# A change to a kernel

A Trainium2 kernel in Tile for eight cores. Each change is traced through the code before it is run; then its result is given, and at the end why.

## The inputs

From the reference program:

~~~python
D_MODEL = 2048
BATCH = 1
SEQ = 256
DEPTH = 1
N_MIXERS = 2
N_A_LAYERS = (DEPTH + N_MIXERS - 1) // N_MIXERS
N_B_LAYERS = DEPTH // N_MIXERS
HGRN_EXPAND = 128
HGRN_HEADS = D_MODEL // HGRN_EXPAND
HGRN_KEY_DIM = HGRN_HEADS * HGRN_EXPAND
HGRN_HEAD_V = D_MODEL // HGRN_HEADS
CHUNK = 64
CONV_WIDTH = 3
FFN_DIM = 5632
EPS = 1e-6
kernel_name = "bidir_hgrn2_shortconv_convffn_hybrid"
_drawn_inputs = setup_float32
def setup_float32(seed: int = 0) -> dict:
    key = jax.random.key(0)
    ks = jax.random.split(key, 16)
    D, K, F = D_MODEL, HGRN_KEY_DIM, FFN_DIM
    nrm = lambda k, shape, scale: jax.random.normal(k, shape, jnp.float32) * scale
    return {
        "x": nrm(ks[0], (BATCH, SEQ, D), 1.0),
        "hgrn_w_in": nrm(ks[1], (N_A_LAYERS, D, 3 * K + 2 * D), D ** -0.5),
        "hgrn_w_out": nrm(ks[2], (N_A_LAYERS, D, D), D ** -0.5),
        "hgrn_gnorm": 1.0 + nrm(ks[3], (N_A_LAYERS, HGRN_HEAD_V), 0.02),
        "hgrn_lower_bounds": nrm(ks[4], (2, N_A_LAYERS, K), 1.0),
        "sconv_w_in": nrm(ks[5], (N_B_LAYERS, D, 3 * D), D ** -0.5),
        "sconv_w_conv": nrm(ks[6], (N_B_LAYERS, CONV_WIDTH, D), CONV_WIDTH ** -0.5),
        "sconv_w_out": nrm(ks[7], (N_B_LAYERS, D, D), D ** -0.5),
        "ffn_w_in": nrm(ks[8], (DEPTH, D, 2 * F), D ** -0.5),
        "ffn_w_conv": nrm(ks[9], (DEPTH, CONV_WIDTH, 2 * F), CONV_WIDTH ** -0.5),
        "ffn_w_out": nrm(ks[10], (DEPTH, F, D), F ** -0.5),
        "norm_pre_mix": 1.0 + nrm(ks[11], (DEPTH, D), 0.02),
        "norm_post_mix": 1.0 + nrm(ks[12], (DEPTH, D), 0.02),
        "norm_pre_ffn": 1.0 + nrm(ks[13], (DEPTH, D), 0.02),
        "norm_post_ffn": 1.0 + nrm(ks[14], (DEPTH, D), 0.02),
    }
def setup_float32(seed=0):
    import zlib
    import numpy as np
    out = dict(_drawn_inputs(seed))
    spreads = {}
    factors = {'hgrn_gnorm': 3.392, 'norm_post_mix': 3.532, 'norm_pre_ffn': 3.352, 'norm_post_ffn': 4.829}
    for name, (base, spread) in spreads.items():
        noise = np.random.default_rng([zlib.crc32(name.encode()), seed]).standard_normal(out[name].shape)
        drawn = base * np.exp(spread * noise) if base else spread * noise
        out[name] = __import__('jax').numpy.asarray(drawn.astype(out[name].dtype))
    for name, factor in factors.items():
        out[name] = (out[name] * factor).astype(out[name].dtype)
    return out
def setup_inputs():
    return {k: jnp.asarray(v).astype(jnp.bfloat16) for k, v in setup_float32(0).items()}
~~~

## The kernel

This version passes the check below. Parts that the changes do not touch are left out, as marked.

~~~python
import dataclasses
import ml_dtypes
import numpy as np
import concourse.bass as bass
import concourse.tile as tile
from concourse import mybir
BF = mybir.dt.bfloat16
F32 = mybir.dt.float32
AF = mybir.ActivationFunctionType
ALU = mybir.AluOpType
AX = mybir.AxisListType
GROUPS = [list(range(8))]
D = 2048
SEQ = 256
FFN = 5632
FL = FFN // 8
EPS = 1e-6
BIG = 1e19
HALVES = ((0, 129), (129, 127))
NJ = (65, 64)
LEVELS = ((0, 0), (1, 1), (2, 2), (3, 3), (5, 4), (6, 5), (7, 6))
NWARM = 7
HOLDS = ((), (19,), (21,))
def input_shard_spec():
    cores = ("core_a", "core_b", "hbm")
    return {
        "hgrn_w_out": (None, None, cores),
        "ffn_w_out": (None, None, cores),
        "norm_post_mix": (None, cores),
        "norm_post_ffn": (None, cores),
    }
def _segment_table():
    t = np.arange(128)
    out = np.zeros((128, 9, 128), np.float32)
    def fill(slot, h, parity):
        for col in range(128):
            blk = col // h
            lo, hi = blk * h, blk * h + h
            odd = (blk % 2) if parity is None else parity
            out[(t >= lo) & (t <= col) if odd else (t > col) & (t < hi), slot, col] = 1.0
    for slot, lvl in LEVELS:
        fill(slot, 1 << lvl, None)
# ... lines 43 to 63 left out
def _parity_table():
    p = np.zeros((8, 128, 2), np.float32)
    for r in range(8):
        p[r, :, 0] = r % 2
        p[r, :, 1] = 1 - r % 2
    return p
def kernel(tc: tile.TileContext, ins: dict, outs: list) -> None:
# ... lines 71 to 84 left out
    with (
        tc.tile_pool(name="const", bufs=1) as cst,
        tc.tile_pool(name="keep", bufs=1) as kp,
        tc.psum_pool(name="banks", bufs=1) as pp,
    ):
        turns = {}
        def bank(b, shape, dt, name):
            if not isinstance(b, int):
                turns[b] = turns.get(b, -1) + 1
                b = b[turns[b] % len(b)]
            return pp.tile(shape, dt, name=name, tag=f"bank{b}")
        TR, DB, ZB = (6, 7), (4, 5, 1), (3, 0, 4, 5, 1, 2)
        ident = cst.tile([128, 128], BF, name="ident")
        rowsA = cst.tile([16, 128], BF, name="rowsA")
        rowsB = cst.tile([21, 128], BF, name="rowsB")
        rowsC = cst.tile([6, FL], BF, name="rowsC")
        segt = cst.tile([128, 2, 9, 128], BF, name="segt")
        mskt = cst.tile([128, 5 * 32 + 256], BF, name="mskt")
        nwb = cst.tile([128, 256], BF, name="nwb")
        par = cst.tile([128, 2], F32, name="par")
        epst = cst.tile([128, 1], F32, name="epst")
        mean1 = cst.tile([128, 1], BF, name="mean1")
        mean2 = cst.tile([128, 1], BF, name="mean2")
        onesb = cst.tile([128, 128], BF, name="onesb")
        onesf = cst.tile([128, 128], F32, name="onesf")
        zero = cst.tile([128, 512], BF, name="zero")
        colsA = cst.tile([128, 16], F32, name="colsA")
        colsB = cst.tile([128, 21], F32, name="colsB")
        w12 = cst.tile([128, 2], F32, name="w12")
        cols2 = cst.tile([128, 7, 6], F32, name="cols2")
        colsm = cst.tile([128, 3], F32, name="colsm")
        xo = kp.tile([128, 2, 256], BF, name="xo")
        xT = kp.tile([128, 16, SEQ], BF, name="xT")
        xoT = kp.tile([128, 2, SEQ], BF, name="xoT")
        wO1 = kp.tile([128, 16, 256], BF, name="wO1")
        wFA = kp.tile([128, 16, 2, 384], BF, name="wFA")
        wFB = kp.tile([128, 16, 2, 320], BF, name="wFB")
        wFm = kp.tile([128, 16, 2, 64], BF, name="wFm")
        wG = kp.tile([128, 8, 5, 256], BF, name="wG")
        wG2 = kp.tile([128, 4, 256], BF, name="wG2")
        malls = [kp.tile([128, 2, 8, (T + 1) // 2 * 2], BF, name=f"mall{hf}") for hf, (_, T) in enumerate(HALVES)]
        stalls = [kp.tile([128, 8, 8], F32, name=f"stall{hf}") for hf in range(2)]
        msts = [kp.tile([128, 2, 4], F32, name=f"mst{hf}") for hf in range(2)]
        mms = [kp.tile([128, 2, (T + 1) // 2 * 2], BF, name=f"mm{hf}") for hf, (_, T) in enumerate(HALVES)]
        sps = [kp.tile([128, 2, 4, T], BF, name=f"sp{hf}") for hf, (_, T) in enumerate(HALVES)]
        yall = [kp.tile([128, 8, SEQ], BF, name="yall0")] + [kp.tile([128, 8, n], BF, name=f"yall1{i}") for i, n in enumerate((130, 128))]
        def rsqrt(dst, src, scale=1.0):
            nc.scalar.activation(dst, src, AF.Ln, scale=scale, bias=epst[0 : src.shape[0], :])
            return nc.scalar.activation(dst, dst, AF.Exp, scale=-0.5)
        xv = x2d.rearrange("(g p) d -> p g d", p=128)
        wv = w_in.rearrange("(c p) (s n) -> p c s n", p=128, s=5)
        def stat_mm(pst, hf, ct, ks, first):
            t0, T = HALVES[hf]
            nj = NJ[hf]
            for j in range(2):
                lo = 0 if j == 0 else T - nj
                for k in ks:
                    nc.tensor.matmul(pst[0:nj, j, k : k + 1], sps[hf][:, ct, k, lo : lo + nj], (mean2 if k == 1 else mean1)[:], start=first and j + k == 0, stop=ct == 1, skip_group_check=True)
        def ffw(c, j):
            if j < 10:
                w, k = (wFA, j % 5) if j % 5 < 3 else (wFB, j % 5 - 3)
                return w[:, c, j // 5, k * 128 : k * 128 + 128]
            return wFm[:, c].rearrange("p s n -> p (s n)")
        def pair(jj):
            return (jj, jj + 5) if jj < 5 else (10,)
        T0 = HALVES[0][1]
        pbs, bs = [], [kp.tile([128, 2, T0], F32, name="b0")]
        def input_term(k, cs):
            for c in cs:
                if c == 0:
                    pbs.append(bank(4, [128, 2, 136], F32, f"pb{k}"))
                for i, j in enumerate(pair(k)):
                    nc.tensor.matmul(pbs[k][:, i, 0:T0], ffw(c, j), xT[:, c, 0:T0], start=c + i == 0, stop=c == 15, skip_group_check=True)
            if c == 15:
                nc.scalar.copy(bs[k][:], pbs[k][:, :, 0:T0])
        with tc.tile_pool(name="stage1", bufs=1) as s1:
            E = [[s1.tile([128, 3, n, 256], BF, name=f"E{i}{p}") for p, n in enumerate((4, 5))] for i in range(2)]
            wA = s1.tile([128, 16, 2, 256], BF, name="wA")
            wB = s1.tile([128, 16, 256], BF, name="wB")
            wC = s1.tile([128, 16, 2, 256], BF, name="wC")
            wCf = wC[:].rearrange("p c s n -> p (c s n)").rearrange("p (a g n) -> p a g n", a=2, g=2)
            xr = [wCf[:, 0, g, :] for g in range(2)]
            def load_x(eng, lo, n):
                eng.dma_start(wCf[:, 0, :, lo * 256 : (lo + n) * 256], xv[:, :, lo * 256 : (lo + n) * 256])
            def load_w(dst, s, i):
                nc.sync.dma_start(dst, wv[:, 4 * i : 4 * i + 4, s, bass.ds(pid * 256, 256)])
            nc.vector.memset(zero[:], 0.0)
            load_x(nc.scalar, 0, 1)
            load_x(nc.scalar, 1, 1)
            load_x(nc.scalar, 2, 2)
            tc.keep_in_program_order(nc.scalar.preload_act_table_set("natural_log_exp_and_others"))
            nc.sync.dma_start(rowsA[:], ins["norm_pre_mix"][0].rearrange("(c p) -> c p", p=128))
            nc.sync.dma_start(ident[:], idn_c[:, :])
            pid = nc.sync.partition_id()
            for i in range(4):
                for s in range(2):
                    load_w(wA[:, 4 * i : 4 * i + 4, s], 1 + s, i)
                if i < 2:
                    load_x(nc.sync, 2 * i + 4, 2)
            nc.sync.dma_start(segt[:, 0], seg_c[:, :].rearrange("p (b c) -> p b c", b=9))
            for i in range(4):
                load_w(wB[:, 4 * i : 4 * i + 4], 0, i)
            nc.sync.dma_start(xo[:], xv[:, :, bass.ds(pid * 256, 256)])
            nc.sync.dma_start(mskt[:], msk_c[:, :])
            def hold(i, ins):
                tc.add_manual_dep(wfd[i].ins, ins.ins.name, sync_edge, reason="exchange first")
            nc.gpsimd.memset(epst[:], EPS)
            for m in mms + msts:
                nc.gpsimd.memset(m[:], 0.0)
            nc.gpsimd.memset(mean1[:], 1.0 / D)
            nc.gpsimd.memset(mean2[:], 2.0 / D)
            nc.gpsimd.memset(onesb[:], 1.0)
            nc.gpsimd.memset(onesf[:], 1.0)
            pidg = nc.gpsimd.partition_id()
            nc.gpsimd.dma_start(rowsB[0:16, :], ins["norm_pre_ffn"][0].rearrange("(c p) -> c p", p=128))
            nc.gpsimd.dma_start(rowsB[16:18, :], ins["norm_post_mix"][0].rearrange("(c p) -> c p", p=128))
            nc.gpsimd.dma_start(rowsB[18:20, :], ins["norm_pre_ffn"][0].rearrange("(c p) -> c p", p=128)[bass.ds(pidg * 2, 2), :])
            nc.gpsimd.dma_start(rowsB[20:21, :], ins["hgrn_gnorm"][:, :])
            nc.gpsimd.dma_start(rowsC[:], f_cv.rearrange("t (s n) -> (t s) n", s=2)[:, bass.ds(pidg * FL, FL)])
            nc.gpsimd.dma_start(nwb[:], ins["norm_post_ffn"][0].partition_broadcast(128))
            nc.gpsimd.dma_start(par[:], par_c[bass.ds(pidg, 1), :, :].rearrange("o p k -> (o p) k"))
            def pick(ap, h, odd):
                return ap.rearrange("p d (b two h) -> p d b two h", two=2, h=h)[:, :, :, odd, :]
            for slot, lvl in LEVELS + ((4, 7), (8, 7)):
                h = 1 << lvl
                for odd in range(2):
# ... lines 211 to 214 left out
                    else:
                        a, b, c = (pick(v, h, odd)[:, 0] for v in (segt[:, 1, slot : slot + 1], segt[:, 0, slot : slot + 1], ident[:].unsqueeze(1)))
                    nc.gpsimd.tensor_tensor(a, b, c, ALU.subtract if odd else add)
            xw0 = s1.tile([128, 16, SEQ], BF, name="xw0")
            junk = s1.tile([128, 128], BF, name="junk")
            ssq0 = cst.tile([128, 2], F32, name="ssq0")
            r0 = cst.tile([128, 2], F32, name="r0")
            nr0 = cst.tile([128, 2], F32, name="nr0")
            wAf = wA[:].rearrange("p c s n -> p (c s n)")
            wBf = wB[:].rearrange("p c n -> p (c n)")
            L = wAf[:, 0:1024].rearrange("p (g n) -> p g n", g=2)
            kr = wAf[:, 1024:2048].rearrange("p (g n) -> p g n", g=2)
            scr = wAf[:, 2048:8192].bitcast(F32)
            qr = s1.tile([128, 2, 256], BF, name="qr")
            vs = wBf[:, 0:512].rearrange("p (g n) -> p g n", g=2)
            Gt = wBf[:, 512:1024].rearrange("p (g n) -> p g n", g=2)
            S = [s1.tile([128, 3, 256], BF, name=f"S{i}") for i in range(2)]
            kd = s1.tile([128, 2, 256], BF, name="kd")
            AT = wBf[:, 1024:2048].rearrange("p (a b c) -> p a b c", a=2, b=2)
            spread = [s1.tile([128, 2, 4, 32], BF, name=f"spread{i}") for i in range(2)]
            comp = s1.tile([128, 2, 2, 32], BF, name="comp")
            yr = [s1.tile([128, 2, 128], BF, name=f"yr{i}") for i in range(2)]
            ysb = [s1.tile([128, SEQ], BF, name=f"ysb{i}") for i in range(2)]
            with tc.tile_pool(name="tmp", bufs=2) as tp:
                pw = bank(0, [128, 512], F32, "pw")
                for i in range(NWARM):
                    nc.tensor.matmul(pw[:], zero[:, 0:128], zero[:], start=True, stop=True)
                pr = bank(TR, [128, 16], BF, "pr")
                nc.tensor.transpose(pr[:], rowsA[:], ident[0:16, 0:16])
                nc.vector.tensor_copy(colsA[:], pr[:])
                for c2 in range(8):
                    pt = bank(TR, [128, 2, 256], BF, "pt")
                    for cc in range(2):
                        for g in range(2):
# ... lines 249 to 251 left out
                    for cc in range(2):
                        c = 2 * c2 + cc
                        nc.vector.tensor_scalar(xw0[:, c, :], xT[:, c, :], colsA[:, c : c + 1], None, mult)
                pr1 = bank(TR, [128, 22], BF, "pr1")
                nc.tensor.transpose(pr1[:, 0:21], rowsB[:], ident[0:21, 0:21])
                nc.vector.tensor_copy(colsB[:], pr1[:, 0:21])
# ... lines 258 to 262 left out
                for i in range(4):
                    nc.sync.dma_start(wO1[:, 4 * i : 4 * i + 4], w_out.rearrange("(c p) n -> p c n", p=128)[:, 4 * i : 4 * i + 4])
                fv = f_in.rearrange("(c p) (s n) -> p c s n", p=128, s=2)
                wfd = []
                for w, off, n in ((wFA, 0, 384), (wFB, 384, 320)):
                    for i in range(16):
                        wfd.append(nc.sync.dma_start(w[:, i], fv[:, i, :, bass.ds(pid * FL + off, n)]))
                for r in range(8):
                    wfd.append(nc.sync.dma_start(wG[:, r], f_out[r * FL : r * FL + 640, :].rearrange("(j p) n -> p j n", p=128)))
                for i in range(2):
                    wfd.append(nc.sync.dma_start(wG2[64 * i : 64 * i + 64], f_out.rearrange("(r a q) n -> a q r n", a=2, q=FL)[i, 640:704]))
                for i in range(16, len(wfd)):
                    tc.add_manual_dep(wfd[i].ins, wfd[i - 4 if i < 32 else i - 3].ins.name, sync_edge, reason="short queue")
# ... lines 276 to 284 left out
                es = {}
                def proj(dst, w, lo, hi):
                    for i in range(lo, hi):
                        c, g = i // 2, i % 2
                        nc.tensor.matmul(dst[:, g, :], xw0[:, c, g * 128 : g * 128 + 128], w(c), start=i == 0, stop=c == 15, skip_group_check=True)
                def work():
# ... lines 291 to 293 left out
                    for hd in range(2):
                        for g in range(2):
                            if g == 0 or hd:
                                pv = bank(((2, 2), (1, 2))[hd][g], [128, 2, 128], F32, f"pv{hd}{g}")
                            for c in range(16):
                                nc.tensor.matmul(pv[:, g, :], xw0[:, c, g * 128 : g * 128 + 128], wC[:, c, 0, hd * 128 : hd * 128 + 128], start=c == 0 and (g == 0 or hd == 1), stop=c == 15, skip_group_check=True)
                                if c == 15:
                                    vs_ready.append((hd, g, pv))
                                yield 1
                vs_ready = []
                def scaled_v():
                    for hd, g, pv in vs_ready:
                        nc.scalar.mul(vs[:, g, hd * 128 : hd * 128 + 128], pv[:, g, :], r0[:, g : g + 1])
                    vs_ready.clear()
                left = [128]
                def fill(n, it=[]):
                    n = max(0, min(n, left[0]))
                    left[0] -= n
                    if not it:
                        it.append(work())
                    while n > 0:
                        n -= next(it[0])
                def silu_a(key, ps):
                    for g in range(2):
                        k = 2048 + 256 * (2 * "qg".index(key) + g)
                        e = scr[:, k : k + 256]
                        es[key, g] = e
                        nc.scalar.activation(e, ps[:, g, :], AF.Exp, scale=nr0[:, g : g + 1])
                        nc.vector.tensor_scalar(e, e, BIG, 1.0, ALU.min, add)
                def silu_b(key):
                    for g in range(2):
                        nc.scalar.activation(es[key, g], es[key, g], AF.Ln)
                def silu_c(key, ps, dst):
                    for g in range(2):
                        nc.scalar.activation(es[key, g], es[key, g], AF.Exp, scale=-1.0)
                        nc.vector.scalar_tensor_tensor(dst[:, g, :], ps[:, g, :], r0[:, g : g + 1], es[key, g], mult, mult)
                def Ev(hd, slot):
                    return E[hd][slot > 3][:, :, slot - 4 * (slot > 3), :]
                def decay(hd, i):
                    part, d, g = i // 4, i // 2 % 2, i % 2
                    lo = 4 * part + (g if part else 0)
                    pd = bank(DB, [128, 4, 128], F32, "pd")
                    nc.tensor.matmul(pd[:], L[:, g, d * 256 + hd * 128 : d * 256 + hd * 128 + 128], segt[:, d, lo : lo + 4, :], start=True, stop=True)
                    nc.scalar.activation(E[hd][lo > 3][:, 2 - 2 * d, lo - 4 * (lo > 3) : lo + 4 - 4 * (lo > 3), g * 128 : g * 128 + 128], pd[:], AF.Exp, scale=-1.0)
                def keys(hd):
                    pk = bank(TR, [128, 2, 256], BF, "pk")
                    for d in range(2):
                        for g in range(2):
                            nc.tensor.transpose(pk[:, 1 - d, g * 128 : g * 128 + 128], kr[:, g, d * 256 + hd * 128 : d * 256 + hd * 128 + 128], ident[:])
                    nc.vector.tensor_copy(S[hd][:, 0:3:2, :], pk[:])
                    nc.gpsimd.tensor_add(kd[:, hd, :], S[hd][:, 0, :], S[hd][:, 2, :])
                def queries(hd):
                    pqt = bank(TR, [128, 256], BF, "pqt")
                    for g in range(2):
                        nc.tensor.transpose(pqt[:, g * 128 : g * 128 + 128], qr[:, g, hd * 128 : hd * 128 + 128], ident[:])
                    nc.vector.tensor_copy(S[hd][:, 1, :], pqt[:])
                def fold(hd, part):
                    for slot, lvl in LEVELS[0:4] if part == 0 else LEVELS[4:]:
                        h = 1 << lvl
                        eng = nc.gpsimd if slot in (6, 7) else nc.vector
                        for odd in range(2):
                            o = slice(odd, odd + 2) if h < 32 else slice(0, 3, 2)
                            eng.tensor_mul(pick(Ev(hd, slot)[:, o, :], h, odd), pick(Ev(hd, slot)[:, 0:3:2, :], h, odd), pick(S[hd][:, 1 - odd : 3 - odd, :], h, odd))
                    if part:
                        for slot, odd in ((4, 0), (8, 1)):
                            c = odd * 128
                            nc.vector.tensor_mul(Ev(hd, slot)[:, 0:3:2, c : c + 128], Ev(hd, slot)[:, 0:3:2, c : c + 128], S[hd][:, 1 - odd : 3 - odd, c : c + 128])
# ... lines 361 to 373 left out
                def near_sum(hd, pc):
                    prod = tp.tile([128, 2, 5, 32], BF, name="prod", tag="prod")
                    nc.vector.tensor_mul(prod[:], pc[:], mskt[:, 0:160].rearrange("p (l t) -> p l t", t=32).unsqueeze(1).to_broadcast([128, 2, 5, 32]))
                    with nc.allow_low_precision("masked terms, one per row"):
                        nc.vector.tensor_reduce(comp[:, hd], prod[:].rearrange("p g l t -> p g t l"), AX.X, add)
                    nc.vector.tensor_mul(spread[hd][:], comp[:, hd].unsqueeze(2).to_broadcast([128, 2, 4, 32]), mskt[:, 288:416].rearrange("p (j t) -> p j t", j=4).unsqueeze(1).to_broadcast([128, 2, 4, 32]))
                def far(hd):
# ... lines 381 to 386 left out
                    for slot, h in ((7, 64), (6, 32)):
                        for g in range(2):
                            for lo in range(0, 128, 2 * h):
                                hi = lo + h
                                o = g * 128
                                nc.tensor.matmul(pa[lo:hi, g, o + hi : o + hi + h], Ev(hd, slot)[:, 2, o + lo : o + hi], Ev(hd, slot)[:, 2, o + hi : o + hi + h], start=True, stop=True, skip_group_check=True, tile_position=(0, lo))
                                nc.tensor.matmul(pa[hi : hi + h, g, o + lo : o + hi], Ev(hd, slot)[:, 0, o + hi : o + hi + h], Ev(hd, slot)[:, 0, o + lo : o + hi], start=True, stop=True, skip_group_check=True, tile_position=(0, hi))
                    return pa
                def far_sum(hd, pa):
                    paf = pa[:].rearrange("p a b -> p (a b)")
                    af = AT[:, hd].rearrange("p a b -> p (a b)")
                    nc.scalar.copy(af[:, 128:384], paf[:, 128:384])
                    ad = af.rearrange("p (a b) -> p a b", b=128)[:, 0:4:3, :]
                    pd_ = paf.rearrange("p (a b) -> p a b", b=128)[:, 0:4:3, :]
                    nc.vector.tensor_mul(ad, pd_, mskt[:, 160:288].unsqueeze(1).to_broadcast([128, 2, 128]))
                    nc.vector.tensor_add(ad, ad, spread[hd][:].rearrange("p g j t -> p g (j t)"))
                def heads_out(hd, sg):
                    for g in range(2):
                        nc.tensor.matmul(po[hd][:, g, :], AT[:, hd, sg, g * 128 : g * 128 + 128], vs[:, sg, hd * 128 : hd * 128 + 128], start=g + sg == 0, stop=sg == 1, skip_group_check=True)
                def head_scale(hd):
                    so = tp.tile([128, 2], F32, name="so", tag="so")
                    for g in range(2):
                        nc.scalar.activation(junk[:, 0:128], po[hd][:, g, :], AF.Square, scale=128**-0.5, accum_out=so[:, g : g + 1])
                    rsqrt(so[:], so[:])
                    for g in range(2):
                        nc.vector.scalar_tensor_tensor(yr[hd][:, g, :], po[hd][:, g, :], so[:, g : g + 1], Gt[:, g, hd * 128 : hd * 128 + 128], mult, mult)
                def turned(hd):
                    py = bank(TR, [128, 2, 128], BF, "py")
                    for g in range(2):
                        nc.tensor.transpose(py[:, g, :], yr[hd][:, g, :], ident[:])
                    return py
                def send_y(hd, py):
                    yi = nc.vector.tensor_scalar(ysb[hd][:], py[:].rearrange("p a b -> p (a b)"), colsB[:, 20:21], None, mult)
                    for i in HOLDS[hd]:
                        hold(i, yi)
                    for i, (lo, n) in enumerate(((0, 130), (128, 128)) if hd else ((0, SEQ),)):
                        ya = yall[hd + i][:]
                        with tc.collective(replica_groups=GROUPS, shared_outs=[ya], sems=1, stream=f"y{hd}{i}") as cc:
                            inc = cc.remote_dma_broadcast_einops(ya, ysb[hd][:, lo : lo + n], remote_sem=cc.sems[0], repeat="R p t -> S p R t")
                            cc.wait_inc(cc.sems[0], inc, acquire=[ya])
                ET = mybir.EngineType
                with tc.manual_schedule(engines={ET.PE, ET.Activation, ET.DVE}):
# ... lines 429 to 442 left out
                    proj(pq, wq, 0, 12)
                    pxo = bank(TR, [128, 2, 256], BF, "pxo")
                    for ct in range(2):
                        for g in range(2):
# ... lines 447 to 477 left out
                    for hf, (t0, T) in enumerate(HALVES):
                        nc.gpsimd.tensor_mul(sps[hf][:, :, 3, :], xoT[:, :, t0 : t0 + T], xoT[:, :, t0 : t0 + T])
                    fill(64 - 128 + left[0])
                    silu_a("g", pg)
# ... lines 482 to 494 left out
                    for g in range(2):
                        nc.gpsimd.tensor_mul(Gt[:, g, :], Gt[:, g, :], es["g", g])
                    fill(12)
                    po = [bank(5 * hd, [128, 2, 128], F32, "po") for hd in range(2)]
# ... lines 499 to 517 left out
        with (
            tc.tile_pool(name="stage2", bufs=1) as s2,
            tc.tile_pool(name="tmp2", bufs=2) as tp,
        ):
            x1o = s2.tile([128, 2, SEQ], BF, name="x1o")
            z = s2.tile([128, 11, SEQ + 2], BF, name="z")
            acts, aalls = [], []
            for hf, (t0, T) in enumerate(HALVES):
                acts.append(s2.tile([128, 6, 128], BF, name=f"act{hf}"))
                aalls.append(s2.tile([128, 8, 6, 128], BF, name=f"aall{hf}"))
            if True:
                mws = [s2.tile([128, 2, T], BF, name=f"mw{hf}") for hf, (_, T) in enumerate(HALVES)]
                pms = [[bank(((1, 2), (3, 0))[hf][ct], [128, 136], F32, f"pm{hf}") for ct in range(2)] for hf in range(2)]
                def mview(hf):
                    return malls[hf][:, :, :, 0 : HALVES[hf][1]].rearrange("p h r t -> p r h t")
                def warm(n):
                    pw = bank(TR, [128, 512], F32, "pw")
                    for i in range(n):
                        nc.tensor.matmul(pw[:], zero[:, 0:128], zero[:], start=True, stop=True)
                def wout(head, hf, ct):
                    t0, T = HALVES[hf]
                    ya, lo = (yall[1 + hf], hf) if head else (yall[0], t0)
                    for r in range(8):
                        nc.tensor.matmul(pms[hf][ct][:, 0:T], wO1[:, 2 * r + head, ct * 128 : ct * 128 + 128], ya[:, r, lo : lo + T], start=head + r == 0, stop=head == 1 and r == 7, skip_group_check=True)
                def payload(hf, ct):
                    T = HALVES[hf][1]
                    msg = mms[hf][:, ct, 0:T]
                    if ct == 0:
                        nc.vector.tensor_scalar(msg, pms[hf][ct][:, 0:T], w12[:, ct : ct + 1], None, mult)
                    else:
                        nc.scalar.mul(msg, pms[hf][ct][:, 0:T], w12[:, ct : ct + 1])
                def send_m(hf, ct, n):
                    mm, mall = mms[hf][:, ct : ct + n], malls[hf][:, ct : ct + n]
                    with tc.collective(replica_groups=GROUPS, shared_outs=[mall], sems=1, stream=f"m{hf}{ct}") as cc:
                        inc = cc.remote_dma_broadcast_einops(mall, mm, remote_sem=cc.sems[0], repeat="R p c t -> S p c R t")
                        cc.wait_inc(cc.sems[0], inc, acquire=[mall])
                def post(hf):
                    t0, T = HALVES[hf]
                    sp, mw = sps[hf], mws[hf]
                    for ct in (1, 0):
                        wp = colsB[:, 16 + ct : 17 + ct]
                        if ct == 0:
                            nc.vector.tensor_scalar(mw[:, ct, :], pms[hf][ct][:, 0:T], wp, None, mult)
                        else:
                            nc.scalar.mul(mw[:, ct, :], pms[hf][ct][:, 0:T], wp)
                        nc.scalar.activation(sp[:, ct, 0, :], pms[hf][ct][:, 0:T], AF.Square)
                    for ct in range(2):
                        nc.vector.tensor_mul(sp[:, ct, 2, :], mw[:, ct, :], mw[:, ct, :])
                        nc.vector.tensor_mul(sp[:, ct, 1, :], mw[:, ct, :], xoT[:, ct, t0 : t0 + T])
                def share(hf):
                    nj = NJ[hf]
                    mst = msts[hf]
                    pst = bank(TR, [128, 2, 4], F32, "pst")
                    for ct in range(2):
                        stat_mm(pst, hf, ct, range(4), ct == 0)
                    nc.vector.tensor_copy(mst[0:nj], pst[0:nj])
                    with tc.collective(replica_groups=GROUPS, shared_outs=[stalls[hf][:]], sems=1, stream=f"s{hf}") as cc:
                        inc = cc.remote_dma_broadcast_einops(stalls[hf][:], mst[:].rearrange("p j k -> p (j k)"), remote_sem=cc.sems[0], repeat="R p t -> S p R t")
                        cc.wait_inc(cc.sems[0], inc, acquire=[stalls[hf][:]])
                h2s, r2s = [], []
                st_, rr_, dg1_, dg2_, r1b_ = [], [], [], [], []
                for hf, (t0, T) in enumerate(HALVES):
                    st_.append(s2.tile([65, 2, 4], F32, name=f"st{hf}"))
                    rr_.append(s2.tile([65, 2, 2], F32, name=f"rr{hf}"))
                    dg1_.append(s2.tile([65, 2, 65], BF, name=f"dg1{hf}"))
                    dg2_.append(s2.tile([65, 2, 65], F32, name=f"dg2{hf}"))
                    r1b_.append(s2.tile([128, T], BF, name=f"r1b{hf}"))
                    r2s.append(s2.tile([128, T], F32, name=f"r2{hf}"))
                    h2s.append(s2.tile([128, 16, T], BF, name=f"h2{hf}"))
                def norm_a(hf):
                    t0, T = HALVES[hf]
                    nj = NJ[hf]
                    st, rr, dg1 = st_[hf], rr_[hf], dg1_[hf]
                    ri = nc.vector.tensor_reduce(st[0:nj].rearrange("p j k -> p (j k)"), stalls[hf][0:nj].rearrange("p r k -> p k r"), AX.X, add)
                    if hf == 0:
                        for i in HOLDS[2]:
                            hold(i, ri)
                    rsqrt(rr[0:nj, 0, :], st[0:nj, :, 0])
                def norm_a2(hf):
                    t0, T = HALVES[hf]
                    nj = NJ[hf]
                    st, rr, dg1 = st_[hf], rr_[hf], dg1_[hf]
                    q1, q2 = rr[0:nj, 0, :], rr[0:nj, 1, :]
                    idb = ident[0:nj, 0:nj].unsqueeze(1).to_broadcast([nj, 2, nj])
                    nc.vector.tensor_mul(dg1[0:nj, :, 0:nj], idb, q1.unsqueeze(2).to_broadcast([nj, 2, nj]))
                    pb = bank(TR, [128, T], F32, "pb")
                    for j in range(2):
                        lo = 0 if j == 0 else T - nj
                        nc.tensor.matmul(pb[:, lo : lo + nj], onesb[0:nj, :], dg1[0:nj, j, 0:nj], start=True, stop=True, skip_group_check=True)
                    nc.vector.tensor_mul(q2, st[0:nj, :, 2], q1)
                    nc.vector.tensor_add(q2, q2, st[0:nj, :, 1])
                    nc.vector.tensor_mul(q2, q2, q1)
                    nc.vector.tensor_add(q2, q2, st[0:nj, :, 3])
                    rsqrt(q2, q2)
                    nc.vector.tensor_copy(r1b_[hf][:], pb[:])
                def piece(hf, r, n):
                    t0, T = HALVES[hf]
                    hv = h2s[hf][:, 2 * r : 2 * r + 2 * n, :]
                    nc.vector.tensor_mul(hv.rearrange("p (r h) t -> p r h t", h=2), mview(hf)[:, r : r + n], r1b_[hf][:].unsqueeze(1).unsqueeze(1).to_broadcast([128, n, 2, T]))
                    nc.vector.tensor_add(hv, hv, xT[:, 2 * r : 2 * r + 2 * n, t0 : t0 + T])
                def resid(hf):
                    t0, T = HALVES[hf]
                    nc.gpsimd.tensor_mul(x1o[:, :, t0 : t0 + T], mws[hf][:], r1b_[hf][:].unsqueeze(1).to_broadcast([128, 2, T]))
                    nc.gpsimd.tensor_add(x1o[:, :, t0 : t0 + T], x1o[:, :, t0 : t0 + T], xoT[:, :, t0 : t0 + T])
                def norm_c(hf):
                    t0, T = HALVES[hf]
                    nj = NJ[hf]
                    rr, dg2 = rr_[hf], dg2_[hf]
                    idb = ident[0:nj, 0:nj].unsqueeze(1).to_broadcast([nj, 2, nj])
                    nc.vector.tensor_mul(dg2[0:nj, :, 0:nj], idb, rr[0:nj, 1, :].unsqueeze(2).to_broadcast([nj, 2, nj]))
                    pb = bank(TR, [128, T], F32, "pb")
                    for j in range(2):
                        lo = 0 if j == 0 else T - nj
                        nc.tensor.matmul(pb[:, lo : lo + nj], onesf[0:nj, :], dg2[0:nj, j, 0:nj], start=True, stop=True, skip_group_check=True)
                    nc.scalar.copy(r2s[hf][:], pb[:])
                def mixed(i):
                    nc.scalar.copy(wFm[:, 4 * i : 4 * i + 4], wFB[:, 4 * i : 4 * i + 4, :, 256:320])
                def tap(j, t):
                    return cols2[:, j % 5, 2 * t + j // 5 : 2 * t + j // 5 + 1] if j < 10 else colsm[:, t : t + 1]
                def glue(hf, jj):
                    js, a0 = pair(jj), hf * 128
                    n = len(js)
                    a = acts[hf]
                    cv = [tp.tile([128, 2, 128], BF, name=f"cv{t}", tag=f"cv{t}", bufs=3) for t in range(3)]
                    for i, j in enumerate(js):
                        for t in range(2):
                            nc.scalar.mul(cv[t][:, i, :], z[:, j, a0 + t : a0 + t + 128], tap(j, t))
                        nc.vector.tensor_scalar(cv[2][:, i, :], z[:, j, a0 + 2 : a0 + 130], tap(j, 2), None, mult)
                    nc.vector.tensor_add(cv[0][:, 0:n], cv[0][:, 0:n], cv[1][:, 0:n])
                    nc.vector.tensor_add(cv[0][:, 0:n], cv[0][:, 0:n], cv[2][:, 0:n])
                    s = tp.tile([128, 128], BF, name="sg", tag="sg", bufs=3)
                    if jj < 5:
                        nc.scalar.activation(s[:], cv[0][:, 0, :], AF.Silu)
                        nc.gpsimd.tensor_mul(a[:, jj, :], s[:], cv[0][:, 1, :])
                    else:
                        nc.scalar.activation(s[64:128, :], cv[0][0:64, 0, :], AF.Silu)
                        for i in range(2):
                            nc.vector.scalar_tensor_tensor(a[64 * i : 64 * i + 64, 5, :], s[64:128, :], par[64:128, 1 - i : 2 - i], cv[0][64:128, 0, :], mult, mult)
                def send(hf, j0, j1):
                    a, al = acts[hf], aalls[hf]
                    with tc.collective(replica_groups=GROUPS, shared_outs=[al[:, :, j0:j1, :]], sems=1, stream=f"a{hf}{j0}") as cc:
                        inc = cc.remote_dma_broadcast_einops(al[:, :, j0:j1, :], a[:, j0:j1, :], remote_sem=cc.sems[0], repeat="R p j t -> S p R j t")
                        cc.wait_inc(cc.sems[0], inc, acquire=[al[:, :, j0:j1, :]])
                def scale_rows(hf, jj, pz):
                    t0, T = HALVES[hf]
                    js = pair(jj)
                    n = len(js)
                    nc.vector.tensor_mul(z[:, js[0] : js[-1] + 1 : 5, 1 + t0 : 1 + t0 + T], pz[:, 0:n, 0:T], r2s[hf][:].unsqueeze(1).to_broadcast([128, n, T]))
                def up(hf, jj):
                    T = HALVES[hf][1]
                    pz = bank(ZB, [128, 2, 136], F32, "pz")
                    for i, j in enumerate(pair(jj)):
                        for c in range(16):
                            nc.tensor.matmul(pz[:, i, 0:T], ffw(c, j), h2s[hf][:, c, :], start=c + i == 0, stop=c == 15, skip_group_check=True)
                    scale_rows(hf, jj, pz)
                    glue(hf, jj)
                with tc.manual_schedule(engines={ET.PE, ET.Activation, ET.DVE}):
                    nc.vector.memset(z[:, :, 0 : SEQ + 2 : SEQ + 1], 0.0)
                    for ct in range(2):
                        wout(0, 0, ct)
                    wout(0, 1, 0)
                    for ct in range(2):
                        wout(1, 0, ct)
                        payload(0, ct)
                        send_m(0, ct, 1)
                    post(0)
                    wout(0, 1, 1)
                    wout(1, 1, 0)
                    share(0)
                    wout(1, 1, 1)
                    for ct in range(2):
                        payload(1, ct)
                    send_m(1, 0, 2)
                    post(1)
                    norm_a(0)
                    pa = bank(5, [128, 2, 136], F32, "pa0")
                    def mixer_term(ct):
                        for r in range(8):
                            for i, j in enumerate(pair(0)):
                                nc.tensor.matmul(pa[:, i, 0:T0], ffw(2 * r + ct, j), mview(0)[:, r, ct, :], start=ct + r + i == 0, stop=ct == 1 and r == 7, skip_group_check=True)
                    mixer_term(0)
                    share(1)
                    norm_a2(0)
                    mixer_term(1)
                    pr2 = bank(TR, [128, 7, 8], BF, "pr2")
                    for j in range(7):
                        lo = j * 128 if j < 6 else 576
                        n = min(128, FL - lo)
                        nc.tensor.transpose(pr2[0:n, j, 0:6], rowsC[:, lo : lo + n], ident[0:6, 0:6])
                    nc.vector.tensor_copy(cols2[:, 0:5, :], pr2[:, 0:5, 0:6])
                    nc.vector.tensor_copy(colsm[0:64, :], pr2[0:64, 5, 0:6:2])
                    nc.vector.tensor_copy(colsm[64:128, :], pr2[64:128, 6, 1:6:2])
                    pz = [bank(1 + k, [128, 2, 136], F32, "pz") for k in range(2)]
                    def part(cs):
                        for c in cs:
                            for k in range(2):
                                for i, j in enumerate(pair(1 + k)):
                                    nc.tensor.matmul(pz[k][:, i, 0:T0], ffw(c, j), h2s[0][:, c, :], start=c + i == 0, stop=c == 15, skip_group_check=True)
                    piece(0, 0, 1)
                    piece(0, 1, 1)
                    part(range(0, 4))
                    piece(0, 2, 2)
                    part(range(4, 8))
                    piece(0, 4, 2)
                    norm_c(0)
                    norm_a(1)
                    piece(0, 6, 2)
                    part(range(8, 10))
                    norm_a2(1)
                    tc.keep_in_program_order(nc.scalar.preload_act_table_set("silu_and_others"))
                    part(range(10, 16))
                    za = s2.tile([128, 2, T0], F32, name="za")
                    row = [128, 2, T0]
                    nc.vector.tensor_mul(za[:], pa[:, :, 0:T0], r1b_[0][:].unsqueeze(1).to_broadcast(row))
                    nc.vector.tensor_add(za[:], za[:], bs[0][:])
                    nc.vector.tensor_mul(z[:, 0:6:5, 1 : 1 + T0], za[:], r2s[0][:].unsqueeze(1).to_broadcast(row))
                    for k in range(2):
                        scale_rows(0, 1 + k, pz[k])
                    for k in range(2):
                        piece(1, 4 * k, 4)
                    for i in range(4):
                        mixed(i)
                with tc.manual_schedule(engines={ET.PE}):
                    for jj in range(3):
                        glue(0, jj)
                    resid(0)
                    resid(1)
                    send(0, 0, 3)
                    up(0, 3)
                    norm_c(1)
                    for jj in range(4, 6):
                        up(0, jj)
                    send(0, 3, 6)
                    a5s = [s2.tile([128, 4, 128], BF, name=f"a5{hf}") for hf in range(2)]
                    def merge(hf):
                        nc.vector.tensor_add(a5s[hf][:], aalls[hf][:, 0:8:2, 5, :], aalls[hf][:, 1:8:2, 5, :])
                    for jj in range(2):
                        up(1, jj)
                    x1r = s2.tile([128, 2, 256], BF, name="x1r")
                    x1all = s2.tile([128, 8, 2, 256], BF, name="x1all")
                    for g in range(2):
                        px = bank(TR, [128, 2, 128], BF, "px")
                        for ct in range(2):
                            nc.tensor.transpose(px[:, ct, :], x1o[:, ct, g * 128 : g * 128 + 128], ident[:])
                        nc.vector.tensor_copy(x1r[:, g, :], px[:].rearrange("p a b -> p (a b)"))
                    with tc.collective(replica_groups=GROUPS, shared_outs=[x1all[:]], sems=1, stream="x1") as cc:
                        inc = cc.remote_dma_broadcast_einops(x1all[:], x1r[:], remote_sem=cc.sems[0], repeat="R p g t -> S p R g t")
                        cc.wait_inc(cc.sems[0], inc, acquire=[x1all[:]])
                    up(1, 2)
                    send(1, 0, 3)
                    merge(0)
                    for jj in range(3, 6):
                        up(1, jj)
                    send(1, 3, 6)
                tc.keep_in_program_order(nc.scalar.preload_act_table_set("natural_log_exp_and_others"))
                fins = [s2.tile([128, 2, 8, 65], F32, name=f"fin{hf}") for hf in range(2)]
                bias = [s2.tile([128, 1], F32, name=f"bias{hf}") for hf in range(2)]
                r3s = [s2.tile([128, 1], F32, name=f"r3{hf}") for hf in range(2)]
                ov = out[0].rearrange("(g p) (r n) -> p g r n", p=128, r=8)
                def down(hf, n, pf2, js):
                    al = aalls[hf]
                    cs = slice(128 * n, 128 * n + 128)
                    for j in js:
                        for r in range(8 if j < 5 else 4):
                            if j < 5:
                                nc.tensor.matmul(pf2[:], al[:, r, j, :], wG[:, r, j, cs], start=j + r == 0, stop=False)
                            else:
                                nc.tensor.matmul(pf2[:], a5s[hf][:, r, :], wG2[:, r, cs], start=False, stop=r == 3)
                def power(hf, n, pf2):
                    cs = slice(128 * n, 128 * n + 128)
                    msg = s2.tile([128, 65], F32, name=f"msg{hf}{n}")
                    fin = fins[hf][:, n]
                    jk = tp.tile([128, 128], BF, name="jk", tag="jk")
                    nc.scalar.activation(jk[:], pf2[:], AF.Square, scale=D**-0.5, accum_out=msg[:, 64:65])
                    nc.vector.tensor_mul(msg[:, 0:64].bitcast(BF), pf2[:], nwb[:, cs])
                    with tc.collective(replica_groups=GROUPS, shared_outs=[fin], sems=1, stream=f"f{hf}{n}") as cc:
                        inc = cc.remote_dma_broadcast_einops(fin, msg[:], remote_sem=cc.sems[0], repeat="R p t -> S p R t")
                        cc.wait_inc(cc.sems[0], inc, acquire=[fin])
                def first_sum(hf):
                    fs = nc.vector.tensor_reduce(bias[hf][:], fins[hf][:, 0, :, 64:65].rearrange("p r o -> p (r o)"), AX.X, add)
                    nc.vector.tensor_scalar(bias[hf][:], bias[hf][:], EPS, None, add)
                    for o in outs0 if hf else ():
                        tc.add_manual_dep(o.ins, fs.ins.name, sync_edge, reason="exchange first")
                def finish(hf):
                    r3 = r3s[hf]
                    nc.vector.tensor_reduce(r3[:], fins[hf][:, 1, :, 64:65].rearrange("p r o -> p (r o)"), AX.X, add)
                    nc.scalar.activation(r3[:], r3[:], AF.Ln, bias=bias[hf][:])
                    nc.scalar.activation(r3[:], r3[:], AF.Exp, scale=-0.5)
                    ob = tp.tile([128, 8, 256], BF, name="ob", tag="ob")
                    def scaled(eng, lo, hi):
                        eng(ob[:, lo:hi, :].rearrange("p r (n t) -> p n r t", n=2), fins[hf][:, :, lo:hi, 0:64].bitcast(BF), r3[:])
                    vmul = lambda o, i, sc: nc.vector.tensor_scalar(o, i, sc, None, mult)
                    scaled(nc.scalar.mul, 7, 8)
                    scaled(nc.scalar.mul, 5, 7)
                    nc.gpsimd.tensor_add(ob[:, 7, :], ob[:, 7, :], x1all[:, 7, hf, :])
                    for lo, hi in ((0, 3), (3, 5)):
                        scaled(vmul, lo, hi)
                        nc.vector.tensor_add(ob[:, lo:hi, :], ob[:, lo:hi, :], x1all[:, lo:hi, hf, :])
                        outs0.append(nc.sync.dma_start(ov[:, hf, lo:hi, :], ob[:, lo:hi, :]))
                    nc.vector.tensor_add(ob[:, 5:7, :], ob[:, 5:7, :], x1all[:, 5:7, hf, :])
                    outs0.append(nc.sync.dma_start(ov[:, hf, 5:8, :], ob[:, 5:8, :]))
                with tc.manual_schedule(engines={ET.PE, ET.Activation, ET.DVE}):
                    outs0 = []
                    pf2 = [bank(TR, [128, 128], F32, "pf2") for _ in range(2)]
                    for js in (range(5), range(5, 6)):
                        for n in range(2):
                            down(0, n, pf2[n], js)
                    for n in range(2):
                        power(0, n, pf2[n])
                    merge(1)
                    first_sum(0)
                    finish(0)
                    for n in range(2):
                        p = bank(ZB, [128, 128], F32, "pf2")
                        down(1, n, p, range(6))
                        power(1, n, p)
                    first_sum(1)
                    finish(1)
~~~

## The check

Each version is built for the chip and then run in the instruction-level simulator with its race detector on. The run must end, and the outputs must be finite and agree with the reference within bounds. A version can fail by a data race, a semaphore race, a deadlock, NaN or inf, wrong values, a read of memory that it has not written, or a refusal by the build. The simulator fills memory that was never written with NaN and refuses most reads of bytes that still belong to an earlier tile. Tile gives a tile its slot at its first write; tiles of one tag take their slots in the order in which the code first writes them, while other ready work may be reordered; a deadlock over slots is found when the kernel is built.

## Change 1, to the kernel above

~~~diff
--- before.py
+++ after.py
@@ -691,22 +691,20 @@
                     post(1)
                     norm_a(0)
                     pa = bank(5, [128, 2, 136], F32, "pa0")
-                    def mixer_term(ct):
-                        for r in range(8):
+                    def mixer_term(ct, rs):
+                        for r in rs:
                             for i, j in enumerate(pair(0)):
                                 nc.tensor.matmul(pa[:, i, 0:T0], ffw(2 * r + ct, j), mview(0)[:, r, ct, :], start=ct + r + i == 0, stop=ct == 1 and r == 7, skip_group_check=True)
-                    mixer_term(0)
+                    mixer_term(0, range(8))
+                    mixer_term(1, range(4))
+                    norm_a2(0)
                     share(1)
-                    norm_a2(0)
-                    mixer_term(1)
-                    pr2 = bank(TR, [128, 7, 8], BF, "pr2")
+                    mixer_term(1, range(4, 8))
+                    pr2 = bank(4, [128, 7, 8], BF, "pr2")
                     for j in range(7):
                         lo = j * 128 if j < 6 else 576
                         n = min(128, FL - lo)
                         nc.tensor.transpose(pr2[0:n, j, 0:6], rowsC[:, lo : lo + n], ident[0:6, 0:6])
-                    nc.vector.tensor_copy(cols2[:, 0:5, :], pr2[:, 0:5, 0:6])
-                    nc.vector.tensor_copy(colsm[0:64, :], pr2[0:64, 5, 0:6:2])
-                    nc.vector.tensor_copy(colsm[64:128, :], pr2[64:128, 6, 1:6:2])
                     pz = [bank(1 + k, [128, 2, 136], F32, "pz") for k in range(2)]
                     def part(cs):
                         for c in cs:
@@ -726,6 +724,9 @@
                     norm_a2(1)
                     tc.keep_in_program_order(nc.scalar.preload_act_table_set("silu_and_others"))
                     part(range(10, 16))
+                    nc.vector.tensor_copy(cols2[:, 0:5, :], pr2[:, 0:5, 0:6])
+                    nc.vector.tensor_copy(colsm[0:64, :], pr2[0:64, 5, 0:6:2])
+                    nc.vector.tensor_copy(colsm[64:128, :], pr2[64:128, 6, 1:6:2])
                     za = s2.tile([128, 2, T0], F32, name="za")
                     row = [128, 2, T0]
                     nc.vector.tensor_mul(za[:], pa[:, :, 0:T0], r1b_[0][:].unsqueeze(1).to_broadcast(row))
@@ -807,15 +808,22 @@
                     def scaled(eng, lo, hi):
                         eng(ob[:, lo:hi, :].rearrange("p r (n t) -> p n r t", n=2), fins[hf][:, :, lo:hi, 0:64].bitcast(BF), r3[:])
                     vmul = lambda o, i, sc: nc.vector.tensor_scalar(o, i, sc, None, mult)
+                    def plus(eng, lo, hi):
+                        eng.tensor_add(ob[:, lo:hi, :], ob[:, lo:hi, :], x1all[:, lo:hi, hf, :])
+                    def store(lo, hi):
+                        outs0.append(nc.sync.dma_start(ov[:, hf, lo:hi, :], ob[:, lo:hi, :]))
                     scaled(nc.scalar.mul, 7, 8)
                     scaled(nc.scalar.mul, 5, 7)
-                    nc.gpsimd.tensor_add(ob[:, 7, :], ob[:, 7, :], x1all[:, 7, hf, :])
-                    for lo, hi in ((0, 3), (3, 5)):
+                    plus(nc.gpsimd, 7, 8)
+                    for lo, hi in ((0, 2), (2, 4)):
                         scaled(vmul, lo, hi)
-                        nc.vector.tensor_add(ob[:, lo:hi, :], ob[:, lo:hi, :], x1all[:, lo:hi, hf, :])
-                        outs0.append(nc.sync.dma_start(ov[:, hf, lo:hi, :], ob[:, lo:hi, :]))
-                    nc.vector.tensor_add(ob[:, 5:7, :], ob[:, 5:7, :], x1all[:, 5:7, hf, :])
-                    outs0.append(nc.sync.dma_start(ov[:, hf, 5:8, :], ob[:, 5:8, :]))
+                        plus(nc.vector, lo, hi)
+                        store(lo, hi)
+                    plus(nc.vector, 5, 7)
+                    store(5, 8)
+                    scaled(vmul, 4, 5)
+                    plus(nc.vector, 4, 5)
+                    store(4, 5)
                 with tc.manual_schedule(engines={ET.PE, ET.Activation, ET.DVE}):
                     outs0 = []
                     pf2 = [bank(TR, [128, 128], F32, "pf2") for _ in range(2)]
~~~

### Trace

1. The hunks, in order.
 - `mixer_term` gains a row range `rs`. The body's indices, the flags and bank 5 (`pa`) stay the same.
 - The calls become `mixer_term(0, range(8))`, `mixer_term(1, range(4))`, `norm_a2(0)`, `share(1)`, `mixer_term(1, range(4, 8))`. `norm_a2(0)` and `share(1)` swap, and both take TR banks (6, 7).
 - `pr2` goes from TR to bank 4, so later TR turns shift by one.
 - The three copies out of `pr2` into `cols2` and `colsm` move behind `part(range(10, 16))`.
 - `finish` gets `plus` and `store`. Column blocks become 0:2, 2:4, 5:8, 4:5, with four stores per half instead of three. Tile `ob` (tag "ob", two slots), `x1all`, `outs0` and the output are touched.

2. Does the split break the accumulation in `pa`? The first call has ct=0, r=0..7, i=0,1, and only r=0, i=0 has `start=ct + r + i == 0` true. The second, ct=1, r=0..3, gives sums of at least 1, so no start. The third, r=4..7, has stop at r=7. In all 32 matmuls run, in the same order as before: 16 + 8 + 8. Between them PE writes `pb` and `pst` in banks 6 and 7. The Trainium skill's PSUM page says a first matmul clears the bits of the bank that holds its output, and only that bank, so bank 5 keeps its bits. The partial sum is safe.

3. Do the inputs of the earlier `mixer_term(1, range(4))` exist? It reads `mview(0)[:, r, 1, :]`, filled by `send_m(0, 1, 1)`, whose `acquire=[mall]` orders the reader. That send is above `post(0)`. Weights are `ffw(2 * r + 1, j)` with j = 0 and 5; j % 5 is 0, so both come from `wFA`. The held loads are `wfd[19]` and `wfd[21]`; entries 16 to 31 are `wFB`, so this PE wait does not reach a load held behind `ri`. Nothing upstream of that message needs `norm_a2(0)`. No cycle here.

4. Can the swap of `norm_a2(0)` and `share(1)` lock the fixed PE, Activation and DVE orders?
 - DVE: `ri`, the `dg1` product, the q2 chain, the copy `r1b_[0]` from `pb`, then the copy into `mst` of half 1.
 - PE: eight matmuls of mixer ct=1, two `pb` matmuls, the `pst` matmuls, mixer ct=1 rows 4..7.
 - Activation: `rsqrt(rr...)` from `norm_a(0)`, then `rsqrt(q2, q2)`.
 - PE's `pb` needs `dg1`, which needs `ri` and the first rsqrt, all ahead in their queues. The DVE copy needs `pb`, ahead on PE. `pst` needs `sps[1]`, finished by `post(1)` and the earlier GpSimd square.
 - Across cores: `share(1)` now waits for `stalls[0]`, which every core sends in `share(0)` earlier. Its `mst` copy already stood behind `ri` on DVE before the change. No core needs half 1's statistics to send half 0's.
 The orders have no loop.

5. TR turns. Call the bank of `share(0)` X and the other Y. The new sequence is: `share(0)` X, `norm_a2(0)` Y, `share(1)` X, `norm_c(0)` Y, `norm_a2(1)` X, `norm_c(1)` Y, `px` X, `px` Y, `pf2` X, `pf2` Y.
 - `share(1)` waits for the `mst` copy of half 0, early on DVE.
 - `norm_c(0)` waits for the `r1b_[0]` copy, which DVE has before `share(1)`.
 - `norm_a2(1)` waits for the `mst` copy of half 1, which DVE has before `piece(0, 0, 1)`.
 - `norm_c(1)` waits for `nc.scalar.copy(r2s[0])`, queued in the first block.
 - The `px` and `pf2` tiles wait for the `r1b_[1]` copy, the `r2s[1]` copy and the `x1r` copies, all earlier in the code and none waiting for a later PE instruction.
 Every release precedes its need, whatever parity the omitted lines leave.

6. Is bank 4 free for `pr2`, and does anyone want it while it is held? The last named owner before it is `pb0` from `input_term`, or a DB tile `pd`. `input_term` is not called in stage 2, whose lines are all printed, and its reader is `nc.scalar.copy(bs[k][:], ...)`; its calls stand in omitted stage 1 lines. `pa0` takes 5, `pms` take 1, 2, 3, 0, the two `pz` take 1 and 2, and the rest take 6 or 7. So from the first transpose to the three copies no other tile asks for bank 4. The next claims are ZB in `up(0, 3)` onwards. Wherever the ZB turn stands, a claim there waits on DVE copies whose source is long written, and DVE reaches them after the pieces and `norm_a2(1)`, which need only PE work ahead of `up(0, 3)`. The hold ends without a circle.

7. Are the `pr2` bytes the same? The transposes write 6 bf16 values at 16-byte offsets j·16, an even count on word boundaries, so each lands at its own address by the PSUM page's rule for two-byte transposes. The copies read `pr2[:, 0:5, 0:6]`, rows 0:64 of j=5 (lo=640, n=64) and rows 64:128 of j=6 (lo=576, n=128). All were written. The tile needs 112 bytes of a 2 KiB bank.

8. Does anything read `cols2` or `colsm` before the moved copies? Only `tap` does, from `glue`, first called as `glue(0, 0)` in the second block, below the copies. The read-after-write edge is tracked. The question closes at that call.

9. Coverage in `finish`. Activation scales 7:8 and 5:7; DVE scales 0:2, 2:4 and 4:5. Adds: GpSimd 7:8, DVE 0:2, 2:4, 5:7, 4:5. Stores: 0:2, 2:4, 5:8, 4:5. Blocks 0..7 are each scaled, added and stored once, in that order. `store(5, 8)` reads block 7 after the GpSimd add, a tracked dependency. All operands are SBUF, legal for GpSimd. For 4:5 the view is [128, 2, 1, 128] on both sides, as with the existing 7:8 on Activation; `r3[:]` is a [128, 1] fp32 scalar.

10. The held stores: `for o in outs0 if hf else ()` now puts four half-0 stores behind `fs` of half 1. Could `fs` wait for one of them? `fs` needs `fins[1]`, which comes from `power(1, n, p)`; that reads PSUM and writes `msg`, not `ob`. The half-1 `ob` takes the second slot (`bufs=2`), so it does not wait for half-0 stores. DVE's half-0 work in `finish`, the new 4:5 pair included, precedes `fs` and waits for `fins[0]`, `r3`, `x1all` and Activation's scaling of 5:7. The sync queue holds four blocked stores, then half 1's four, which come after `fs` anyway. No cycle.

11. Weighing. No fault was found. The riskiest new access is the late read of `pr2` in bank 4, closed by the bank list in stage 2: no allocation of bank 4 before `up(0, 3)`. The changed order of `share(1)` is closed by `ri` already standing ahead of it on DVE. Some doubt remains over the omitted stage 1 users of bank 4. The forecast is a pass.

Verdict before the run: it passes the check (chance of passing: 93 in 100).

### Result

The version passed the check.

## Why change 1 passed

A near version deadlocked:

~~~text
concourse.bass_interp.DeadlockException: Deadlock detected!
Tile pb_1215 (needed by I-1216, InstMatmult from kernel.py::606) is waiting for a slot of tag 'bank6' of pool 'banks' (bufs=1); all of that tag's slots are held by pr2_1146.
If the tiles on a line above must be live at the same time, raise bufs= for their tag or give some of them another tag.
Core 0, ins I-1217, InstMatmult from kernel.py::606 deadlocked waiting for instruction I-1216, InstMatmult from kernel.py::606 to start in instruction I-1217
Core 0, ins I-1224, InstTensorCopy from kernel.py::612 deadlocked waiting for instruction I-1216, InstMatmult from kernel.py::606 to complete in instruction I-1224
[cut]
~~~

From that version to this one:

~~~diff
--- before.py
+++ after.py
@@ -701,5 +701,5 @@
                     share(1)
                     mixer_term(1, range(4, 8))
-                    pr2 = bank(TR, [128, 7, 8], BF, "pr2")
+                    pr2 = bank(4, [128, 7, 8], BF, "pr2")
                     for j in range(7):
                         lo = j * 128 if j < 6 else 576
~~~

The rule comes from the message and the code: `pr2` keeps its bank until its last reader runs, each bank tag has one slot (`bufs=1`), and PE, Activation and DVE keep the written order inside `manual_schedule`. This change moves the three `pr2` copies behind `part(range(10, 16))`, so behind `norm_a2(1)` on DVE.

With `pr2` on TR, the turns run `norm_a2(0)`, `share(1)`, `pr2`, `norm_c(0)`, `norm_a2(1)` over two alternating banks. So `pr2` and the `pb` of `norm_a2(1)` get the same bank. The near version's message shows this: `pb_1215` waits for `bank6`, held by `pr2_1146`. I-1216 and I-1217 are matmuls into that `pb`; I-1224 is likely `nc.vector.tensor_copy(r1b_[hf][:], pb[:])`, as `norm_c` evacuates with `nc.scalar.copy`. That copy needs the matmul, the matmul needs the bank, and the `pr2` copies that free it stand behind I-1224 on DVE.

`pr2 = bank(4, [128, 7, 8], BF, "pr2")` breaks the circle. `norm_a2(1)` then takes the bank of `share(1)`, freed by `nc.vector.tensor_copy(mst[0:nj], pst[0:nj])`, earlier on DVE. No stage 2 line claims bank 4 before `up(0, 3)`, which follows the copies. In the kernel before the change `pr2` also sat on TR, but its copies stood before the pieces and so before `norm_a2(1)`.

On a chip. No chip run of this version is shown, and a pass in the simulator leaves that open.

The trace in hindsight. The forecast was right. Steps 5 and 6 decided it: step 5 recounts the TR turns without `pr2` and finds that `norm_a2(1)` waits only for the `mst` copy of half 1; step 6 finds no claim on bank 4 while `pr2` holds it. Step 5 did not say what a TR `pr2` would have done, but its count gives that directly. Recounted: 16 + 8 + 8 matmuls in `pa`, 112 bytes in `pr2`, four stores per half. Step 6 leaned on left-out stage 1 lines for earlier users of bank 4; the pass settles that doubt for the checker.

To carry over. When the readers of a PSUM tile move later in a fixed engine order, count the turns of its bank rotation between the tile's first write and its new last read. If another tile takes that bank in between, the bank's tag has one slot (`bufs=1`), and the other tile's own reader precedes the moved ones on the same engine, the order deadlocks; a bank that nobody claims meanwhile is one cure, the one taken here.
